# A change to a kernel

A Trainium2 kernel in raw Bass. Each change is traced through the code before it is run; then its result is given, and at the end why.

## The inputs

From the reference program:

~~~python
D_MODEL = 1024
BATCH = 1
SEQ = 512
DEPTH = 2
D_MIX = D_MODEL
MLA_HEADS = 4
MLA_NOPE = 128
MLA_ROPE = 64
MLA_V = 128
MLA_Q_RANK = 256
MLA_KV_RANK = 128
MLA_WIDTH = MLA_HEADS * MLA_V
ROPE_BASE = 10000.0
Q_BLOCK = 128
RWKV_WIDTH = D_MIX - MLA_WIDTH
RWKV_HEAD = 64
RWKV_HEADS = RWKV_WIDTH // RWKV_HEAD
DECAY_LORA = 64
AAA_LORA = 64
GATE_LORA = 128
GN_EPS = 64e-5
D_FF = 2816
CONV_W = 3
EPS = 1e-6
MLA_SIZES = (MLA_Q_RANK, MLA_KV_RANK, MLA_ROPE)
RWKV_SIZES = (RWKV_WIDTH, RWKV_WIDTH, RWKV_WIDTH, DECAY_LORA, DECAY_LORA, AAA_LORA, AAA_LORA, GATE_LORA)
MLA_IN = MLA_Q_RANK + MLA_KV_RANK + MLA_ROPE
RWKV_IN = 3 * RWKV_WIDTH + 2 * DECAY_LORA + 2 * AAA_LORA + GATE_LORA
D_IN = MLA_IN + RWKV_IN
kernel_name = 'hybrid_mla_rwkv7_convffn_adaln_encoder'
~~~

The reference program's inputs, by name, type and shape:

~~~text
x: float32 [1, 512, 1024]
c: float32 [1, 1024]
positions: int32 [1, 512]
ada_w: float32 [2, 1024, 6144]
ada_b: float32 [2, 6144]
w_in: float32 [2, 1024, 2368]
mla_q_norm: float32 [2, 256]
mla_w_uq: float32 [2, 256, 768]
mla_kv_norm: float32 [2, 128]
mla_w_ukv: float32 [2, 128, 1024]
mla_out_norm: float32 [2, 512]
rwkv_mu: float32 [2, 2, 1920]
rwkv_w0: float32 [2, 2, 512]
rwkv_w2: float32 [2, 2, 64, 512]
rwkv_a0: float32 [2, 2, 512]
rwkv_a2: float32 [2, 2, 64, 512]
rwkv_g2: float32 [2, 128, 512]
rwkv_k_k: float32 [2, 512]
rwkv_k_a: float32 [2, 512]
rwkv_r_k: float32 [2, 8, 64]
rwkv_gn_g: float32 [2, 512]
rwkv_gn_b: float32 [2, 512]
w_out: float32 [2, 1024, 1024]
ffn_w_up: float32 [2, 1024, 5632]
ffn_conv_w: float32 [2, 3, 2816]
ffn_conv_b: float32 [2, 2816]
ffn_w_down: float32 [2, 2816, 1024]
final_norm: float32 [1024]
~~~

## The kernel

This version passes the check below. Parts that the changes do not touch are left out, as marked.

~~~python
import numpy as np
import concourse.bass as bass
from concourse import mybir
from contextlib import ExitStack
F32 = mybir.dt.float32
F32R = mybir.dt.float32r
I32 = mybir.dt.int32
ALU = mybir.AluOpType
ACT = mybir.ActivationFunctionType
AX = mybir.AxisListType
P = 128
DM, SEQ, DEPTH = 1024, 512, 2
KD = DM // P
HEADS, NOPE, ROPE, VD = 4, 128, 64, 128
QR, KVR = 256, 128
QB = KVR_B = 2
RW = 512
RB = RW // P
# ... lines 19 to 22 left out
NF = FF // P
# ... lines 24 to 35 left out
PRM, _n = {}, 0
for _name, _w in _SIZES:
    PRM[_name] = _n
    _n += _w
NPRM = _n
DRV = {"w0h": 0, "a0h": 8, "ka_h": 16, "ka_c": 20, "r_kh": 24, "mu_c": 28}
NDRV = 43
K_ID, K_ONE, K_BD, K_SWAP, K_CEN, K_GM, K_SCAN, K_FREQ, K_SIGN, K_EPS, K_GNEPS, K_KKEPS, K_HEAD, K_GAIN = (
    0, 128, 256, 384, 512, 640, 896, 1408, 1409, 1410, 1411, 1412, 1413, 1415)
NCST = 1415 + KD
class Steps:
    def __init__(self, sem, names):
        self.sem, self.names, self.turn = sem, names, 0
        self.index = {n: i for i, n in enumerate(names)}
        assert len(self.index) == len(names)
    def one(self, name):
        assert self.names[self.turn % len(self.names)] == name, (name, self.names[self.turn % len(self.names)])
        self.turn += 1
        return 1
    def at(self, name, rnd):
        return (rnd + 1) * len(self.names) + (self.index[name] + 1)
    def before(self, name, rnd):
        return rnd * len(self.names) + (self.index[name] + 1)
def trunk(nc, x, c, pos, cst, prm, tiles, mlp, ada, mlaw, lora, out):
    ctx = ExitStack()
    with ctx:
# ... lines 62 to 67 left out
        def steps(name, names):
            return Steps(ctx.enter_context(nc.semaphore(name)), names)
# ... lines 70 to 83 left out
        CST = sb("constants", NCST)
        PR = sb("params", NPRM)
        DR = sb("derived", NDRV)
        TRIG = sb("cos_sin", 2 * SEQ)
        RING, RING_R = two_names("proj_weights", 3 * KD * P)
        RING_P, RING_H = two_names("proj_weights_hi", 3 * KD * P)
        SQ = sb("squares", 2 * SEQ)
        RS = sb("rstd", 2 * SEQ)
        MODR = sb("mod_raw", 48)
        MOD = sb("mod", 48)
        MIX, MIX_R = two_names("mixer_inputs", NF * SEQ)
        WORK, WORK_R = two_names("work", 24224)
        CACT = sb("c_act", DM)[:, :]
        XL = sb("lane_inverse", 1056)
        PS = [ctx.enter_context(nc.psum_tensor(f"bank{i}", [P, 512], F32)) for i in range(3)]
# ... lines 99 to 104 left out
        at = lambda t, b: t[:, bass.ds(b * SEQ, SEQ)]
        col = lambda t, i: t[:, bass.ds(i, 1)] if not isinstance(i, int) else t[:, i:i + 1]
        ident = CST[:, K_ID:K_ID + P]
        ones = CST[:, K_ONE:K_ONE + P]
        head_ones = CST[:, K_BD:K_BD + P]
        swap = CST[:, K_SWAP:K_SWAP + P]
# ... lines 111 to 113 left out
        k_eps, k_gneps, k_kkeps = CST[:, K_EPS:K_EPS + 1], CST[:, K_GNEPS:K_GNEPS + 1], CST[:, K_KKEPS:K_KKEPS + 1]
        cos, sin = TRIG[:, 0:SEQ], TRIG[:, SEQ:2 * SEQ]
# ... lines 116 to 120 left out
        sq = [SQ[:, i * SEQ:(i + 1) * SEQ] for i in range(2)]
        rs = [RS[:, i * SEQ:(i + 1) * SEQ] for i in range(2)]
        R0, K0, V0, KK0, XW, XA, XG, LORA = 0, 4, 8, 12, 16, 17, 18, 19
        mix = lambda i: MIX[:, i * SEQ:(i + 1) * SEQ]
# ... lines 125 to 130 left out
        MW_IN = [view(WORK, 4096 + i * 2048, 2, KD, P) for i in range(2)]
        MW_L = [view(WORK_R, 4096 + i * 2048, 2, KD, P) for i in range(2)]
        MW_H = [view(Y_R, i * 2048, 2, KD, P) for i in range(2)]
        CV = [WORK[:, 13568 + i * SEQ:13568 + (i + 1) * SEQ] for i in range(2)]
        TH = [WORK[:, 14592 + i * SEQ:14592 + (i + 1) * SEQ] for i in range(2)]
        ADA = [WORK[:, 15872 + i * DM:15872 + (i + 1) * DM] for i in range(2)]
# ... lines 137 to 139 left out
        ADA0 = [WORK[:, 2048 + i * DM:2048 + (i + 1) * DM] for i in range(8)] + [MIX[:, i * DM:(i + 1) * DM] for i in range(8)]
        POS_IN = WORK[:, 13568:14080]
        TANH_C = WORK[:, 14592:15616]
        RAW = view(WORK, 4096, 4, SEQ)
        LAT = view(WORK, 6144, 3, SEQ)
        MW = WORK[:, 7680:8960]
        KPE = [WORK[:, 8960:9472], WORK[:, 13568:14080]]
        o = 9472
        QN = view(WORK, o, 2, SEQ)
        QPR = WORK[:, o + 1024:o + 1536]
        QPE = WORK[:, o + 1536:o + 2048]
# ... lines 151 to 157 stand in the diff
        mi = lambda d, e, c: (2 * d + e) * NCH + c
        ZR = [[view(WORK, 2048 * p + 1024 * d, NCH, 2, C) for d in range(2)] for p in range(2)]
        BK = [[view(WORK, 4096 + 2048 * p + 1024 * d, NCH, 2, C) for d in range(2)] for p in range(2)]
        GR = [view(WORK, 8192, 2, 2, P), view(WORK, 8704, 2, 2, P), view(RS, 512, 2, 2, P)]
        TV = [view(WORK, 9216 + 512 * p, 2, 2, P) for p in range(2)]
        XT = [view(WORK, 10240 + 1024 * p, 2, NCH, C) for p in range(2)]
        XD = view(WORK, 12288, NM, 32)
        X0T = view(WORK, 13312, NM, 32)
        LB = view(WORK, 14336, NM, C)
        LL = WORK[:, 16384:17440]
        LT = WORK[:, 17440:17568]
        XC = WORK[:, 17568:17696]
        XR = WORK[:, 17696:17952]
        LW, AA, PI = [[WORK[:, o + 512 * d:o + 512 * d + 512] for d in range(2)] for o in (17952, 18976, 22048)]
        KDD = LW
        CW, PP = PI, [RING_P[:, 512 * d:512 * d + 512] for d in range(2)]
        LTMP = WORK[:, 20000:22048]
        VBR = [WORK[:, 23072 + 576 * p:23648 + 576 * p] for p in range(2)]
        YS, YQ = sq
# ... lines 177 to 183 left out
        l_rw = view(MIX, LORA * SEQ, RB, 3, P)
        head = [CST[:, K_HEAD + e:K_HEAD + e + 1] for e in range(2)]
# ... lines 186 to 195 left out
        ada0_in = [sem(f"ada0_in{i}") for i in range(4)]
        pos_in, c_in = sem("pos_in"), sem("c_in")
        mla_in, lora_in, out_done = sem("mla_in"), sem("lora_in"), sem("out_done")
        cact_done, mod_kept = sem("cact_done"), sem("mod_kept")
# ... lines 200 to 206 stand in the diff
        nrm_v = steps("nrm_v", ["t0"] + [n for k in range(1, KD) for n in (f"t{k}", f"l{k - 1}")] + [f"l{KD - 1}"])
        spl_a = steps("spl_a", [f"t{k}" for k in range(3)])
        spl_q = steps("spl_q", [f"t{k}" for k in range(3)])
        y_a = steps("y_a", [f"y{k}" for k in range(KD)])
# ... lines 211 to 214 left out
        act_a = steps("act_a", ["h0", "h1"])
        act_v = steps("act_v", ["l0", "l1"])
        lay_v = steps("lay_v", ["modA", "modA1", "w0h", "kah", "kac", "rkh", "mu01", "muc", "modB", "modB1", "modC"])
        in_a = steps("in_a", ["raw0", "raw1", "raw2", "raw3", "xw", "xa", "txw", "xg", "txg"])
# ... lines 219 to 227 stand in the diff
        att_p = ["qA", "qB", "qp", "kA", "kB", "v0", "v1", "perm"]
        for i in range(10):
            if i < 8:
                att_p.append(f"sc{i}")
# ... lines 232 to 235 left out
            if i >= 2:
                att_p.append(f"tr{i - 2}")
                att_a.append(f"pt{i - 2}")
            if i in (6, 9):
                att_p.append(f"pv{i // 9}")
            if i in (7, 9):
                att_v.append(f"o{i // 9}")
        att_a, att_v, att_p = steps("att_a", att_a), steps("att_v", att_v), steps("att_p", att_p)
        on_a = steps("on_a", [f"sq{i}" for i in range(4)] + ["ln", "rs"])
# ... lines 245 to 273 left out
        passed = {"sp": sem("sp_passed"), "pe": sem("pe_passed"), "dve": sem("dve_passed"), "pool": sem("pool_passed")}
# ... lines 275 to 281 left out
        def _(sp):
# ... lines 283 to 285 left out
            sp.dma_start(CST[:, :], cst).then_inc(const_in, 16)
# ... lines 287 to 289 left out
            sp.dma_start(PR[:, :], prm[0]).then_inc(prm_in, 16)
# ... lines 291 to 307 left out
            for l in range(DEPTH):
                if l:
                    sp.wait_ge(up_v.sem, up_v.before("a1", l * (NF // 2)))
                    sp.dma_start(PR[:, :], prm[l]).then_inc(prm_in, 16)
# ... lines 312 to 316 left out
                    load_ada(26)
                for t in range(7):
                    load_tile(l, t)
                    if l == 0 and t >= 5:
# ... lines 321 to 326 stand in the diff
                        sp.dma_start(ring[(7 + i) % 3], tiles[l * NTILE + b * 3 + (7 + i + 3)]).then_inc(
                            ring_in[(7 + i) % 3], 16)
                    if l == 0:
                        load_rest(4 + b)
# ... lines 331 to 338 stand in the diff
                    load_rest(10)
                    load_rest(11)
                    sp.wait_ge(ada_done.sem, ada_done.at("a1", 19))
                    settle(sp, "sp")
                    sp.dma_start(X[:, :].rearrange("p (k t) -> p k t", k=KD), x).then_inc(x_again, 16)
                sp.wait_ge(up_v.sem, up_v.before("a1", l * (NF // 2)))
# ... lines 345 to 398 left out
        def _(pe):
            credit(pe, [tile_done, nrm_p, sta_p, att_p, on_p, ear_p, bon_p, tri_p, lev_p, sc_p, tl_p, up_p, dnw_p, down_p])
            mm = pe.matmul
# ... lines 402 to 479 left out
            def scan_gram(it, s):
# ... lines 481 to 483 left out
                else:
                    pe.wait_ge(sc_v.sem, sc_v.before(f"G{NCH - 1}", it))
# ... lines 486 to 491 left out
            def scan_tokens(it, b, s):
# ... lines 493 to 495 left out
                else:
                    pe.wait_ge(sc_a.sem, sc_a.before(f"T{NCH - 1}", it))
# ... lines 498 to 535 left out
            def scan_update(it, s):
# ... lines 537 to 543 left out
                if s == 0:
                    pe.wait_ge(tl_a.sem, tl_a.before("y", it))
# ... lines 546 to 549 left out
            def tail_centre(it):
                pe.wait_ge(tl_a.sem, tl_a.at("y", it))
                pe.wait_ge(tl_v.sem, tl_v.before("gt", it))
                own(tl_p, mm(PS[5][:, :], centre, YS, start=True, stop=True), "cen")
            def tail_variance(it):
                pe.wait_ge(tl_a.sem, tl_a.at("sq", it))
                own(tl_p, mm(PS[6][:, :], head_ones, YQ, start=True, stop=True), "GV")
            def tail_gate(it, b):
                pe.wait_ge(tl_a.sem, tl_a.at("ln", it))
                own(tl_p, mm(PS[6][:, :], l_rw[:, b, 2, :], mix(XG), start=True, stop=True), "gate")
            def rwkv_round(l, cur, nxt):
                it, new, old = l * RB + cur, l * RB + nxt, l * RB + cur - 1
                scan, build, trail, early = cur >= 0, nxt < RB, cur > 0, nxt + 1 < RB
                for s in range(NCH):
# ... lines 564 to 588 left out
                    if early and s == 4:
                        pe.wait_ge(bon_v.sem, bon_v.at("bon", new))
                        if trail:
                            pe.wait_ge(tl_a.sem, tl_a.at("ln", old))
# ... lines 593 to 609 left out
            def norm_sum(n, k):
                pe.wait_ge(nrm_a.sem, nrm_a.at(f"sq{k}", n))
                mm(PS[7][:, :], ones, sq[k % 2], start=(k == 0), stop=(k == KD - 1)).then_inc(nrm_p.sem, nrm_p.one(f"sum{k}"))
# ... lines 613 to 615 left out
            def products(t, bank, hi, lo, first, last):
                for k in range(first, last):
                    ins = mm3(PS[bank][:, :], ring_h[t % 3][:, k, :], ring_l[t % 3][:, k, :], hi(k), lo(k), k == 0, k == KD - 1)
                if last == KD:
                    ins.then_inc(tile_done.sem, tile_done.one(f"t{t % 3}"))
            def project(l, t, bank, part):
                pe.wait_ge(spl_q.sem, l * NTILE + t + (1 + 3))
                for k in range(KD):
                    part(k)
                    products(t, bank, hhk, hlk, k, k + 1)
# ... lines 626 to 630 left out
            for l in range(DEPTH):
                norm_sums(2 * l)
                pe.wait_ge(spl_q.sem, l * NTILE + 2 + 3)
                for k in range(KD):
                    pe.wait_ge(nrm_v.sem, nrm_v.at(f"l{k}", 2 * l))
                    for t in range(2):
                        last = mm3(PS[t][:, :], ring_h[t][:, k, :], ring_l[t][:, k, :], hhk(k), hlk(k), k == 0, k == KD - 1)
                        if k == KD - 1:
# ... lines 639 to 644 stand in the diff
                        pe.wait_ge(spl_q.sem, l * NTILE + b * 3 + (t + 1 + 3))
                        pe.wait_ge(in_v.sem, in_v.at(("xw2", "xa2", "xg2")[i], l))
                        pe.wait_ge(rkv_v.sem, rkv_v.before(("r2", "k2", "v2")[i], l * RB + b))
# ... lines 648 to 660 stand in the diff
                    wkv = MW[:, 768:1280]
                    pe.wait_ge(mla_in, (it + 1) * 16)
                    pe.wait_ge(sta_v.sem, sta_v.at("kvn", l))
                    pe.wait_ge(sta_a.sem, sta_a.at("ln5", l))
                    pe.wait_ge(att_v.sem, att_v.before("o1", it))
                    pe.wait_ge(att_a.sem, att_a.before("pt7", it))
                    for j, name in enumerate(("qA", "qB", "qp")):
                        for k in range(2):
                            last = mm(PS[j][:, :], wq[:, k, j * P:(j + 1) * P], LAT[:, k, :], start=(k == 0), stop=(k == 1))
                        last.then_inc(att_p.sem, att_p.one(name))
                    for j, name in enumerate(("kA", "kB")):
                        mm(PS[3 + j][:, :], wkv[:, j * P:(j + 1) * P], LAT[:, 2, :], start=True,
                           stop=True).then_inc(att_p.sem, att_p.one(name))
                    for j in range(2):
                        for u in range(2):
                            tb = 2 * j + u
                            last = mm(PS[5 + j][:, u * 256:(u + 1) * 256], LAT[:, 2, tb * P:(tb + 1) * P], wkv[:, 256:512],
                                      start=True, stop=True)
                        last.then_inc(att_p.sem, att_p.one(f"v{j}"))
                    pe.wait_ge(att_a.sem, att_a.at("qp", it))
                    mm(PS[7][:, :], swap, QPR, start=True, stop=True).then_inc(att_p.sem, att_p.one("perm"))
                    pe.wait_ge(att_v.sem, att_v.at("rp3", it))
                    pe.wait_ge(att_a.sem, att_a.at("qB", it))
                    for i in range(10):
                        if i < 8:
                            e, qb = divmod(i, 4)
                            bank = PS[(0, 1, 7)[i % 3]]
# ... lines 688 to 690 left out
                            mm(bank[:, :], QPE[:, qb * P:(qb + 1) * P], KPE[e], start=False,
                               stop=True).then_inc(att_p.sem, att_p.one(f"sc{i}"))
                        if i >= 2:
# ... lines 694 to 699 left out
                            last.then_inc(att_p.sem, att_p.one(f"tr{j}"))
                        if i in (6, 9):
# ... lines 702 to 706 left out
                            last.then_inc(att_p.sem, att_p.one(f"pv{e}"))
                for i in range(4):
                    pe.wait_ge(on_a.sem, on_a.at(f"sq{i}", l))
                    mm(PS[6][:, :], ones, sq[i % 2], start=(i == 0), stop=(i == 3)).then_inc(on_p.sem, on_p.one(f"s{i}"))
                pe.wait_ge(on_a.sem, on_a.at("rs", l))
# ... lines 712 to 739 left out
                def up_tile(i, q):
                    pe.wait_ge(up_v.sem, up_v.before(f"a{q}", l * (NF // 2) + i))
# ... lines 742 to 747 left out
                pe.wait_ge(up_v.sem, up_v.before("a0", l * (NF // 2)))
# ... lines 749 to 782 left out
        def _(act):
# ... lines 784 to 786 left out
            F(TANH_C, CACT, ACT.Tanh, scale=0.5).then_inc(pro_a.sem, pro_a.one("tanh"))
            act.wait_ge(const_in, 16)
            act.wait_ge(x_in, 16)
            def trig():
                act.wait_ge(pro_v.sem, pro_v.at("s15", 0))
                F(sin, sin, ACT.Sin).then_inc(pro_a.sem, pro_a.one("sin"))
                F(cos, cos, ACT.Sin).then_inc(pro_a.sem, pro_a.one("cos"))
            def logs_next():
                F(spare, k_eps, ACT.Ln)
# ... lines 796 to 804 left out
            def square(n, k):
# ... lines 806 to 808 left out
                F(sq[k % 2], xk(k), ACT.Square).then_inc(nrm_a.sem, nrm_a.one(f"sq{k}"))
            def norm(n, h=True, first=0, last_but_one=lambda: None, second_half=lambda: None, before_rows=lambda: None):
# ... lines 811 to 818 left out
                F(rs[0], PS[7][:, :], ACT.Ln, bias=k_eps, scale=1.0 / DM).then_inc(nrm_a.sem, nrm_a.one("ln"))
                act.wait_ge(nrm_a.sem, nrm_a.at("ln", n))
# ... lines 821 to 824 left out
                for k in range(KD):
                    act.wait_ge(nrm_v.sem, nrm_v.at(f"t{k}", n))
                    F(hhk(k), hk(k), ACT.Identity, bias=MOD[:, h + k:h + k + 1]).then_inc(nrm_a.sem, nrm_a.one(f"h{k}"))
            def own(s, ins, name):
                ins.then_inc(s.sem, s.one(name))
            def early_decay(it, b):
                act.wait_ge(bon_p.sem, bon_p.before("BON", it))
# ... lines 832 to 851 left out
            def backward_values(it, b):
                act.wait_ge(sc_p.sem, sc_p.before(f"K{NCH - 1}", max(it - 1, 0)))
# ... lines 854 to 871 left out
            def diagonal(it, q):
                src = XD[32 * q:32 * q + 32].rearrange("p (d e c) t -> p e d c t", d=2, e=2)[:, 1]
# ... lines 874 to 903 left out
            def tail_take(it):
                act.wait_ge(sc_p.sem, sc_p.at("Y", it))
                act.wait_ge(tl_p.sem, tl_p.before("cen", it))
# ... lines 907 to 917 left out
            def tail_scale(it):
                act.wait_ge(tl_a.sem, tl_a.at("ln", it))
# ... lines 920 to 970 left out
            def scaled(bank, dst, j):
                return F(dst, PS[bank][:, :], ACT.Identity, scale=col(DR, DRV["mu_c"] + j))
            for l in range(DEPTH):
# ... lines 974 to 980 left out
                    first_two()
                    norm(2 * l, 0)
                for j in range(4):
# ... lines 984 to 989 stand in the diff
                    split_tile(l, j + 6)
                    act.wait_ge(tile_done.sem, l * NTILE + (4 + j + 1 + 3))
                    scaled(4 + j, mix((XW, XA, XG)[j]), j).then_inc(in_a.sem, in_a.one(name))
                    if j == 1:
                        act.wait_ge(in_v.sem, in_v.at("xw2", l))
                        F(mix(XW), mix(XW), ACT.Tanh).then_inc(in_a.sem, in_a.one("txw"))
# ... lines 996 to 1034 stand in the diff
                            if i >= 3:
                                act.wait_ge(att_p.sem, att_p.at(f"tr{i - 3}", it))
                            F(PB[i % 3], PS[(0, 1, 7)[i % 3]][:, :], ACT.Exp, bias=nmax[:, i:i + 1],
                              accum_out=rsum[:, i:i + 1]).then_inc(att_a.sem, att_a.one(f"ex{i}"))
                        if i >= 2:
                            j = i - 2
                            e, qb = divmod(j, 4)
                            act.wait_ge(att_p.sem, att_p.at(f"tr{j}", it))
                            F(PTb[e][:, :, qb * P:(qb + 1) * P], PS[2 + j % 2][:, :].rearrange("p (a b) -> p a b", a=4),
                              ACT.Identity).then_inc(att_a.sem, att_a.one(f"pt{j}"))
                logs_next()
                for i in range(4):
# ... lines 1047 to 1049 left out
                    F(sq[i % 2], yk(i), ACT.Square).then_inc(on_a.sem, on_a.one(f"sq{i}"))
                act.wait_ge(on_p.sem, on_p.at("s3", l))
                F(rs[0], PS[6][:, :], ACT.Ln, bias=k_eps, scale=1.0 / (HEADS * VD)).then_inc(on_a.sem, on_a.one("ln"))
                act.wait_ge(on_a.sem, on_a.at("ln", l))
                F(rs[1], rs[0], ACT.Exp, scale=-0.5).then_inc(on_a.sem, on_a.one("rs"))
# ... lines 1055 to 1084 left out
                with act.Fori(0, NF // 2) as i:
                    it = l * (NF // 2) + i
                    for q in range(2):
# ... lines 1088 to 1092 left out
                        act.wait_ge(up_v.sem, up_v.before(f"s{q}", it))
                        F(CV[q], PS[2 * q][:, :], ACT.Identity, bias=col(PR, i * 2 + (PRM["conv_b"] + q)),
                          scale=col(PR, i * 2 + (PRM["conv_w"] + NF + q))).then_inc(up_a.sem, up_a.one(f"cv{q}"))
                        act.wait_ge(up_v.sem, up_v.at(f"c2{q}", it))
                        act.wait_ge(up_v.sem, up_v.before(f"a{q}", it))
                        F(TH[q], CV[q], ACT.Tanh, scale=0.5).then_inc(up_a.sem, up_a.one(f"th{q}"))
                def split_acts(w, q):
                    for j in range(2):
                        F(ACT_H[q][:, j, :], MIX[:, bass.ds(w * (2 * SEQ) + j * SEQ, SEQ)], ACT.Identity).then_inc(
# ... lines 1102 to 1117 left out
        def _(dve):
            credit(dve, [x_ready, ada_done, pro_v, nrm_v, lay_v, in_v, rkv_v, sta_v, att_v, on_v, pre_v, bon_v, inv_v, sc_v, tl_v, up_v, y_v, msp_v, act_v])
            TSC, TTT, STT = dve.tensor_scalar, dve.tensor_tensor, dve.scalar_tensor_tensor
# ... lines 1121 to 1124 left out
            STT(CACT, TANH_C, 1.0, CACT, ALU.add, ALU.mult).then_inc(cact_done, 1)
            dve.wait_ge(cact_done, 1)
            def ada_cols(j, rnd, slots=ADA):
                if not (isinstance(rnd, int) and rnd == 0):
                    dve.wait_ge(mod_kept, rnd)
                for u in range(2):
                    if slots is ADA:
                        dve.wait_ge(ada_in[u], (rnd - 19) * 16)
                    dve.tensor_tensor_reduce(out=slots[u], in0=slots[u], in1=CACT, scale=0.5, scalar=0.0, op0=ALU.mult,
                                             op1=ALU.add, accum_out=dots[:, u:u + 1]).then_inc(ada_done.sem, ada_done.one(f"a{u}"))
                dve.wait_ge(ada_done.sem, ada_done.at("a1", rnd))
                dve.tensor_copy(MODR[:, bass.ds(j, 2)] if not isinstance(j, int) else MODR[:, j:j + 2], dots[:, :]).then_inc(
                    mod_kept, 1)
            def ada_rest(n):
                dve.wait_ge(adax_in[n % 2], (n // 2 + 1) * 32)
                ada_cols(16 + 2 * n, 8 + n, ADAX[n % 2])
# ... lines 1141 to 1146 left out
            def angles():
# ... lines 1148 to 1155 left out
                def pro(ins):
                    ins.then_inc(pro_v.sem, pro_v.one(f"s{n[0]}"))
                    dve.wait_ge(pro_v.sem, pro_v.at(f"s{n[0]}", 0))
# ... lines 1159 to 1162 left out
                for dst, quarter in ((sin, 0.0), (cos, 0.25)):
# ... lines 1164 to 1169 left out
                    if quarter:
                        TSC(dst, dst, float(np.pi / 2), limit, ALU.add, ALU.min).then_inc(pro_v.sem, pro_v.one("s14"))
                        dve.wait_ge(pro_v.sem, pro_v.at("s14", 0))
                        TSC(dst, dst, -limit, None, ALU.max).then_inc(pro_v.sem, pro_v.one("s15"))
# ... lines 1174 to 1177 left out
            def lanes_ready():
                dve.memset(XL[:, :], 0.0).then_inc(lane_v, 1)
                dve.wait_ge(lane_v, 1)
                dve.tensor_copy(XL[:, :].rearrange("p (a x) -> p a x", x=33)[:, :, 0], ones[:, 0:32]).then_inc(lane_v, 1)
# ... lines 1182 to 1282 left out
            def inverse_out(it):
                dve.wait_ge(lev_p.sem, lev_p.before("Z1", it))
                dve.wait_ge(lev_a.sem, lev_a.before("D1", it))
# ... lines 1286 to 1288 left out
            def diagonal(it, q):
                dve.wait_ge(inv_v.sem, inv_v.at("out", it))
                src = XD[32 * q:32 * q + 32].rearrange("p (d e c) t -> p e d c t", d=2, e=2)[:, 0]
# ... lines 1292 to 1300 left out
            def tail_norm(it, b):
                dve.wait_ge(tl_p.sem, tl_p.at("gate", it))
                dve.wait_ge(tl_a.sem, tl_a.at("rs", it))
# ... lines 1304 to 1308 left out
            def y_rest(l, k):
                dve.wait_ge(y_a.sem, y_a.at(f"y{k}", l))
                TTT(ylk(k), yk(k), plain(yhk(k)), ALU.subtract).then_inc(y_v.sem, y_v.one(f"y{k}"))
# ... lines 1312 to 1372 left out
            def norm_rows(n, sc, sh):
                def rest(k):
                    dve.wait_ge(nrm_a.sem, nrm_a.at(f"h{k}", n))
                    STT(hlk(k), hk(k), MOD[:, sh + k:sh + k + 1], plain(hhk(k)), ALU.add, ALU.subtract).then_inc(
                        nrm_v.sem, nrm_v.one(f"l{k}"))
                dve.wait_ge(nrm_a.sem, nrm_a.at("rstd", n))
                for k in range(KD):
                    STT(hk(k), xk(k), MOD[:, sc + k:sc + k + 1], rs[1], ALU.mult, ALU.mult).then_inc(nrm_v.sem, nrm_v.one(f"t{k}"))
# ... lines 1381 to 1383 left out
            def rest_mlp(l, u, q):
                dve.wait_ge(msp_a.sem, msp_a.at("h1", l * NMLP + u))
                TTT(MW_L[q][:, 1], MW_IN[q][:, 1], plain(MW_H[q][:, 1]), ALU.subtract).then_inc(msp_v.sem, msp_v.one("l1"))
            def shift(bank, dst, j, s, a, b, rnd):
                STT(dst[:, 1:SEQ], PS[bank][:, 0:SEQ - 1], col(PR, j + PRM["mu0"]), dst[:, 1:SEQ], ALU.mult, ALU.add).then_inc(s.sem, s.one(a))
                dve.wait_ge(s.sem, s.at(a, rnd))
                return STT(dst[:, 0:SEQ - 1], PS[bank][:, 1:SEQ], col(PR, j + PRM["mu1"]), dst[:, 0:SEQ - 1], ALU.mult, ALU.add)
            for l in range(DEPTH):
# ... lines 1392 to 1398 left out
                lay(TTT(MOD[:, 0:16], MODR[:, 0:16], PR[:, 0:16], ALU.add), "modA")
                lay(TSC(MOD[:, 8:16], MOD[:, 8:16], 1.0, None, ALU.add), "modA1")
                lay(TSC(dcol("w0h", 16), pcol("w0", 16), 0.5, None, ALU.mult), "w0h")
                lay(TSC(dcol("ka_h", 4), pcol("k_a", 4), 0.5, None, ALU.mult), "kah")
                lay(TSC(dcol("ka_c", 4), pcol("k_a", 4), -0.5, 1.0, ALU.mult, ALU.add), "kac")
                lay(TSC(dcol("r_kh", 4), pcol("r_k", 4), 0.5, None, ALU.mult), "rkh")
                lay(TTT(dcol("mu_c", 15), pcol("mu0", 15), pcol("mu1", 15), ALU.add), "mu01")
                lay(TSC(dcol("mu_c", 15), dcol("mu_c", 15), -1.0, 1.0, ALU.mult, ALU.add), "muc")
# ... lines 1407 to 1410 left out
                for j, name in enumerate(("xw", "xa", "xg")):
                    dve.wait_ge(in_a.sem, in_a.at(name, l))
                    shift(4 + j, mix((XW, XA, XG)[j]), j, in_v, f"{name}1", f"{name}2", l).then_inc(in_v.sem, in_v.one(f"{name}2"))
                    if l == 0:
                        ada_rest(j)
                    elif j < 2:
                        ada_cols(44 + 2 * j, l * 24 + (22 + j))
                dve.wait_ge(in_a.sem, in_a.at("txg", l))
# ... lines 1419 to 1446 stand in the diff
                        sta_v.sem, sta_v.one(f"qn{k}"))
                dve.wait_ge(sta_a.sem, sta_a.at("rs1", l))
# ... lines 1449 to 1459 stand in the diff
                    for j in range(2):
                        dve.wait_ge(att_p.sem, att_p.at(f"v{j}", it))
                        dve.tensor_copy(VT_A[:, 2 * j:2 * j + 2, :], PS[5 + j][:, :].rearrange("p (a b) -> p a b", a=2)).then_inc(
                            att_v.sem, att_v.one(f"v{j}"))
                    dve.wait_ge(att_p.sem, att_p.at("perm", it))
                    dve.wait_ge(att_a.sem, att_a.at("qp", it))
                    TTT(KT1, QPR, cos, ALU.mult).then_inc(att_v.sem, att_v.one("rp1"))
                    TTT(KT2, PS[7][:, :], sin, ALU.mult).then_inc(att_v.sem, att_v.one("rp2"))
                    dve.wait_ge(att_v.sem, att_v.at("rp2", it))
                    TTT(QPE, KT1, KT2, ALU.add).then_inc(att_v.sem, att_v.one("rp3"))
                    for i in range(10):
                        if i < 8:
                            dve.wait_ge(att_p.sem, att_p.at(f"sc{i}", it))
                            dve.tensor_reduce(nmax[:, i:i + 1], PS[(0, 1, 7)[i % 3]][:, :], AX.X, ALU.max).then_inc(
# ... lines 1474 to 1479 stand in the diff
                            dve.reciprocal(rsum[:, j:i], rsum[:, j:i]).then_inc(att_v.sem, att_v.one(f"rc{j}"))
                            dve.wait_ge(att_v.sem, att_v.at(f"rc{j}", it))
                            TSC(PB[j % 3], PB[j % 3], rsum[:, j:i], None, ALU.mult).then_inc(att_v.sem, att_v.one(f"pn{j}"))
                        if i in (7, 9):
                            e = i // 9
                            dve.wait_ge(att_p.sem, att_p.at(f"pv{e}", it))
                            dve.tensor_copy(Y[:, bass.ds(hp * (2 * SEQ) + e * SEQ, SEQ)], PS[4 + e][:, :]).then_inc(
                                att_v.sem, att_v.one(f"o{e}"))
                    if l == 0:
                        ada_rest(8 + 2 * hp)
                        ada_rest(9 + 2 * hp)
                dve.wait_ge(on_a.sem, on_a.at("rs", l))
                for i in range(4):
                    STT(yk(i), yk(i), PR[:, PRM["out_gain"] + i:PRM["out_gain"] + i + 1], rs[1], ALU.mult, ALU.mult).then_inc(
# ... lines 1494 to 1498 left out
                lay(TTT(MOD[:, 16:40], MODR[:, 16:40], PR[:, 16:40], ALU.add), "modB")
# ... lines 1500 to 1514 left out
                for m in range(KD):
                    dve.wait_ge(tile_done.sem, l * NTILE + (NPROJ + m + 1 + 3))
                    STT(xk(m), PS[OUT_BANK[m % 4]][:, :], MOD[:, 16 + m:17 + m], xk(m), ALU.mult, ALU.add).then_inc(x_ready.sem, x_ready.one(f"x{m}"))
                rest_mlp(l, 0, 0)
                norm_rows(2 * l + 1, 32, 24)
                def up_tiles(first, count, ada_from):
                    with dve.Fori(0, count) as i:
                        it = l * (NF // 2) + i + first
                        for q in range(2):
                            rest_mlp(l, i * 2 + (2 * first + q + 1), 1 - q)
                            dve.wait_ge(up_a.sem, up_a.at(f"cv{q}", it))
                            STT(CV[q][:, 1:SEQ], PS[2 * q][:, 0:SEQ - 1], col(PR, i * 2 + (PRM["conv_w"] + 2 * first + q)),
                                CV[q][:, 1:SEQ], ALU.mult, ALU.add).then_inc(up_v.sem, up_v.one(f"c1{q}"))
                            dve.wait_ge(up_v.sem, up_v.at(f"c1{q}", it))
                            STT(CV[q][:, 0:SEQ - 1], PS[2 * q][:, 1:SEQ], col(PR, i * 2 + (PRM["conv_w"] + 2 * NF + 2 * first + q)),
                                CV[q][:, 0:SEQ - 1], ALU.mult, ALU.add).then_inc(up_v.sem, up_v.one(f"c2{q}"))
# ... lines 1531 to 1533 left out
                            STT(TH[q], TH[q], 1.0, CV[q], ALU.add, ALU.mult).then_inc(up_v.sem, up_v.one(f"s{q}"))
# ... lines 1535 to 1548 left out
                def rest_acts(w, q):
                    for j in range(2):
                        block, rest = (t[:, bass.ds(w * (2 * SEQ) + j * SEQ, SEQ)] for t in (MIX, MIX_R))
                        dve.wait_ge(act_a.sem, act_a.at(f"h{j}", l * NDN + w))
                        TTT(rest, block, plain(ACT_H[q][:, j, :]), ALU.subtract).then_inc(act_v.sem, act_v.one(f"l{j}"))
# ... lines 1554 to 1564 left out
                for m in range(KD):
                    dve.wait_ge(down_p.sem, down_p.at(f"m{m}", l))
                    STT(xk(m), PS[DN_BANK[m]][:, :], MOD[:, 40 + m:41 + m], xk(m), ALU.mult, ALU.add).then_inc(
                        x_ready.sem, x_ready.one(f"x{m}"))
            dve.wait_ge(nrm_a.sem, nrm_a.at("rstd", 2 * DEPTH))
            for k in range(KD):
                STT(xk(k), xk(k), CST[:, K_GAIN + k:K_GAIN + k + 1], rs[1], ALU.mult, ALU.mult).then_inc(
                    x_ready.sem, x_ready.one(f"x{k}"))
        @block.gpsimd
        def _(pool):
# ... lines 1575 to 1583 left out
            for l in range(DEPTH):
# ... lines 1585 to 1587 left out
                pool.wait_ge(att_p.sem, att_p.at("pv1", l * 2 + 1))
# ... lines 1589 to 1619 left out
def kernel(**inputs):
# ... lines 1621 to 1628 left out
    prm, tiles, mlp, ada, mlaw, lora = [], [], [], [], [], []
    base = 448
    for l in range(DEPTH):
        win = a["w_in"][l]
        kpe = np.concatenate([win[:, :384], win[:, 384:448], win[:, 384:448], win[:, base + 1536:]], axis=1)
        rkv = win[:, base:base + 1536]
# ... lines 1635 to 1645 left out
        for hp in range(2):
# ... lines 1647 to 1675 left out
~~~

## The check

Each version is built for the chip and then run in the instruction-level simulator with its race detector on. The run must end, and the outputs must be finite and agree with the reference within bounds. A version can fail by a data race, a semaphore race, a deadlock, NaN or inf, wrong values, a read of memory that it has not written, or a refusal by the build. The simulator fills memory that was never written with NaN and refuses most reads of bytes that still belong to an earlier tile. The race detector takes semaphore waits and drains, with what follows from them, as order. Queue order serves between TensorE's matmuls and transposes, except in the row-tile case below; on another engine it does not order a compute instruction's write after an earlier compute instruction's read, whatever the distance. It also counts as data races, when nothing orders them, two engines on one PSUM bank and 32-partition quadrant, reads included; two matmuls from different row tiles of one tiling mode into one bank and quadrant; and two Pool instructions in which different Q7 cores both read or both write the same 16 partitions, the cores being counted from each operand's start partition. A wait on an engine's compute instruction covers its earlier compute instructions. Most reads of SBUF or PSUM bytes last written under another tensor's name are refused, padding included.

## Change 1, to the kernel above

~~~diff
--- before.py
+++ after.py
@@ -151,7 +151,9 @@
         KN = view(WORK, o + 2048, 2, SEQ)
         VT_A = view(WORK, o + 3072, 4, 2 * P)
         PB = [WORK[:, 0:512], WORK[:, 512:1024], WORK[:, 14080:14592]]
-        LOGS = [WORK[:, o + SEQ * i:o + SEQ * i + SEQ] for i in range(6)]
+        EARLY1, EARLY2 = WORK[:, 14080:14592], WORK[:, 14592:15104]
+        LOGS = rs + [WORK[:, 14592:15104], WORK[:, 15104:15616]] + rs
+        SQ_STAT = sq + [LAT[:, 2, :]]
         PTb = [view(WORK, 17920 - 2048 * (1 - e) , 4, SEQ) for e in range(2)]
         KT1 = WORK[:, 0:512]
         KT2 = WORK[:, 512:1024]
@@ -200,7 +202,7 @@
         x_ready = steps("x_ready", [f"x{k}" for k in range(KD)])
         tile_done = steps("tile_done", [f"t{k}" for k in range(3)])
         ada_done = steps("ada_done", ["a0", "a1"])
-        pro_v = steps("pro_v", [f"s{i}" for i in range(16)])
+        pro_v = steps("pro_v", [f"s{i}" for i in range(17)])
         pro_a = steps("pro_a", ["tanh", "sin", "cos"])
         nrm_a = steps("nrm_a", [f"sq{k}" for k in range(KD)] + ["ln", "rstd"] + [f"h{k}" for k in range(KD)])
         nrm_p = steps("nrm_p", [f"sum{k}" for k in range(KD)])
@@ -219,9 +221,10 @@
         in_v = steps("in_v", ["xw1", "xw2", "xa1", "xa2", "xg1", "xg2", "sxg"])
         rkv_a = steps("rkv_a", ["r", "k", "v"])
         rkv_v = steps("rkv_v", ["r1", "r2", "k1", "k2", "v1", "v2"])
-        sta_p = steps("sta_p", [f"s{i}" for i in range(7)] + ["perm"])
-        sta_a = steps("sta_a", [f"sq{i}" for i in range(7)] + [f"{w}{i}" for w in ("ln", "rs") for i in range(6)])
-        sta_v = steps("sta_v", [f"kk{b}" for b in range(4)] + ["kp1", "kp2", "kp3", "kpm0", "kpm1", "qn0", "qn1", "kvn"]
+        sta_p = steps("sta_p", ["s0", "s1", "s2", "perm"] + [f"s{i}" for i in range(3, 7)])
+        sta_a = steps("sta_a", ["sq0", "sq1", "sq2", "ln0", "ln1", "rs0", "rs1"] + [n for b in range(RB) for n in (f"sq{3 + b}", f"ln{2 + b}")]
+                      + [f"rs{2 + b}" for b in range(RB)])
+        sta_v = steps("sta_v", ["kp1", "kp2", "kp3", "kpm0", "kpm1", "qn0", "qn1", "kvn"] + [f"kk{b}" for b in range(4)]
                       + [f"kkn{b}" for b in range(4)])
         att_a = ["qA", "qB", "qp"]
         att_v = ["kA", "kB", "v0", "v1", "rp1", "rp2", "rp3"]
@@ -321,6 +324,8 @@
                         load_rest(t - 3)
                     if l and t == 5:
                         load_ada(27)
+                sp.wait_ge(att_p.sem, att_p.before("v1", l * 2))
+                sp.dma_start(MW, mlaw[l, 0]).then_inc(mla_in, 16)
                 for b in range(RB):
                     for i in range(3):
                         sp.wait_ge(tile_done.sem, l * NTILE + b * 3 + (7 + i + 4))
@@ -331,8 +336,9 @@
                 if l == 0:
                     load_rest(8)
                 for hp in range(HEADS // 2):
-                    sp.wait_ge(att_p.sem, att_p.before("v1", l * 2 + hp))
-                    sp.dma_start(MW, mlaw[l, hp]).then_inc(mla_in, 16)
+                    if hp:
+                        sp.wait_ge(att_p.sem, att_p.before("v1", l * 2 + hp))
+                        sp.dma_start(MW, mlaw[l, hp]).then_inc(mla_in, 16)
                     if l == 0 and hp == 0:
                         load_rest(9)
                 if l == 0:
@@ -639,6 +645,11 @@
                             last.then_inc(tile_done.sem, tile_done.one(f"t{t}"))
                 for t in range(2, 7):
                     project(l, t, t, lambda k: None)
+                for i in range(3):
+                    pe.wait_ge(sta_a.sem, sta_a.at(f"sq{i}", l))
+                    mm(PS[i // 2][:, :], ones, SQ_STAT[i], start=(i != 1), stop=(i != 0)).then_inc(sta_p.sem, sta_p.one(f"s{i}"))
+                pe.wait_ge(in_a.sem, in_a.at("raw3", l))
+                mm(PS[2][:, :], swap, RAW[:, 3, :], start=True, stop=True).then_inc(sta_p.sem, sta_p.one("perm"))
                 for b in range(RB):
                     for i in range(3):
                         t, bank = 7 + i, 4 + i
@@ -648,13 +659,11 @@
                         for k in range(KD):
                             last = mm3(PS[bank][:, :], ring_h[t % 3][:, k, :], ring_l[t % 3][:, k, :], hhk(k), hlk(k), k == 0, k == KD - 1)
                         last.then_inc(tile_done.sem, tile_done.one(f"t{t % 3}"))
+                    pe.wait_ge(sta_a.sem, sta_a.at(f"sq{3 + b}", l))
+                    if b == 2:
+                        pe.wait_ge(sta_v.sem, sta_v.at("kp2", l))
+                    mm(PS[b][:, :], head_ones, sq[b % 2], start=True, stop=True).then_inc(sta_p.sem, sta_p.one(f"s{3 + b}"))
                 pe.wait_ge(rkv_v.sem, rkv_v.at("v2", l * RB + RB - 1))
-                for i in range(7):
-                    pe.wait_ge(sta_a.sem, sta_a.at(f"sq{i}", l))
-                    bank = (0, 0, 1, 2, 3, 4, 5)[i]
-                    mm(PS[bank][:, :], ones if i < 3 else head_ones, sq[i % 2], start=(i != 1),
-                       stop=(i != 0)).then_inc(sta_p.sem, sta_p.one(f"s{i}"))
-                mm(PS[6][:, :], swap, RAW[:, 3, :], start=True, stop=True).then_inc(sta_p.sem, sta_p.one("perm"))
                 for hp in range(HEADS // 2):
                     it = l * 2 + hp
                     wq = MW[:, 0:768].rearrange("p (c n) -> p c n", c=2)
@@ -984,6 +993,9 @@
                     split_tile(l, j + 2)
                     act.wait_ge(tile_done.sem, l * NTILE + (j + 1 + 3))
                     F(RAW[:, j, :], PS[j][:, :], ACT.Identity).then_inc(in_a.sem, in_a.one(f"raw{j}"))
+                for i in range(3):
+                    act.wait_ge(in_a.sem, in_a.at(f"raw{i}", l))
+                    F(SQ_STAT[i], RAW[:, i, :], ACT.Square).then_inc(sta_a.sem, sta_a.one(f"sq{i}"))
                 if l == 0:
                     trig()
                 for j, name in enumerate(("xw", "xa", "xg")):
@@ -996,39 +1008,37 @@
                     if j == 2:
                         act.wait_ge(in_v.sem, in_v.at("xg2", l))
                         F(mix(XG), mix(XG), ACT.Tanh, scale=0.5).then_inc(in_a.sem, in_a.one("txg"))
+                for i in range(2):
+                    act.wait_ge(sta_p.sem, sta_p.at(f"s{i + 1}", l))
+                    F(LOGS[i], PS[i][:, :], ACT.Ln, bias=k_eps, scale=(1.0 / QR, 1.0 / KVR)[i]).then_inc(sta_a.sem, sta_a.one(f"ln{i}"))
+                for i in range(2):
+                    act.wait_ge(sta_a.sem, sta_a.at(f"ln{i}", l))
+                    F(LOGS[i], LOGS[i], ACT.Exp, scale=-0.5).then_inc(sta_a.sem, sta_a.one(f"rs{i}"))
                 for b in range(RB):
                     for i, name in enumerate("rkv"):
                         s = (9 + i) % 3
                         act.wait_ge(ring_in[s], (l * (NTILE // 3) + b + ((9 + i) // 3 + 1)) * 16)
                         F(ring_h[s], ring[s], ACT.Identity).then_inc(spl_a.sem, spl_a.one(f"t{s}"))
+                        if i == 2:
+                            act.wait_ge(sta_v.sem, sta_v.at(f"kk{b}", l))
+                            act.wait_ge(sta_p.sem, sta_p.at(f"s{1 + b}" if b >= 2 else "s1", l))
+                            F(sq[b % 2], mix(KK0 + b), ACT.Square).then_inc(sta_a.sem, sta_a.one(f"sq{3 + b}"))
                         act.wait_ge(tile_done.sem, l * NTILE + b * 3 + (7 + i + 1 + 3))
                         scaled(4 + i, MIX[:, bass.ds(b * SEQ + 4 * i * SEQ, SEQ)], b * 3 + (3 + i)).then_inc(rkv_a.sem, rkv_a.one(name))
-                logs_next()
-                for i in range(7):
-                    if i >= 2:
-                        act.wait_ge(sta_p.sem, sta_p.at(f"s{i - 2}", l))
-                    if i < 3:
-                        if i == 0:
-                            act.wait_ge(in_a.sem, in_a.at("txg", l))
-                        src = RAW[:, i, :]
-                    else:
-                        act.wait_ge(sta_v.sem, sta_v.at(f"kk{i - 3}", l))
-                        src = mix(KK0 + i - 3)
-                    F(sq[i % 2], src, ACT.Square).then_inc(sta_a.sem, sta_a.one(f"sq{i}"))
-                for i in range(6):
-                    act.wait_ge(sta_p.sem, sta_p.at(f"s{i + 1}", l))
-                    F(LOGS[i], PS[i][:, :], ACT.Ln, bias=k_eps if i < 2 else k_kkeps,
-                      scale=(1.0 / QR, 1.0 / KVR, 1, 1, 1, 1)[i]).then_inc(sta_a.sem, sta_a.one(f"ln{i}"))
-                for i in range(6):
-                    act.wait_ge(sta_a.sem, sta_a.at(f"ln{i}", l))
-                    F(LOGS[i], LOGS[i], ACT.Exp, scale=-0.5).then_inc(sta_a.sem, sta_a.one(f"rs{i}"))
+                    act.wait_ge(sta_p.sem, sta_p.at(f"s{3 + b}", l))
+                    if b >= 2:
+                        act.wait_ge(sta_v.sem, sta_v.at("kvn", l))
+                    F(LOGS[2 + b], PS[b][:, :], ACT.Ln, bias=k_kkeps, scale=1).then_inc(sta_a.sem, sta_a.one(f"ln{2 + b}"))
                 for hp in range(HEADS // 2):
                     it = l * 2 + hp
-                    act.wait_ge(sta_v.sem, sta_v.at("kkn3", l))
                     act.wait_ge(att_p.sem, att_p.before("pv1", it))
                     for j, (name, dst) in enumerate((("qA", QN[:, 0, :]), ("qB", QN[:, 1, :]), ("qp", QPR))):
                         act.wait_ge(att_p.sem, att_p.at(name, it))
                         F(dst, PS[j][:, :], ACT.Identity, scale=SCALE).then_inc(att_a.sem, att_a.one(name))
+                    if hp == 0:
+                        for i in range(2, 6):
+                            act.wait_ge(sta_a.sem, sta_a.at(f"ln{i}", l))
+                            F(LOGS[i], LOGS[i], ACT.Exp, scale=-0.5).then_inc(sta_a.sem, sta_a.one(f"rs{i}"))
                     for i in range(10):
                         if i < 8:
                             act.wait_ge(att_v.sem, att_v.at(f"nm{i}", it))
@@ -1419,28 +1429,16 @@
                 TSC(mix(XG), mix(XG), 1.0, 0.5, ALU.add, ALU.mult).then_inc(in_v.sem, in_v.one("sxg"))
                 if l == 0:
                     dve.wait_ge(pro_a.sem, pro_a.at("cos", 0))
-                    TSC(sin, sin, CST[:, K_SIGN:K_SIGN + 1], None, ALU.mult)
-                for b in range(RB):
-                    for i, name in enumerate("rkv"):
-                        dve.wait_ge(rkv_a.sem, rkv_a.at(name, l * RB + b))
-                        shift(4 + i, MIX[:, bass.ds(b * SEQ + 4 * i * SEQ, SEQ)], b * 3 + (3 + i), rkv_v, f"{name}1", f"{name}2",
-                              l * RB + b).then_inc(rkv_v.sem, rkv_v.one(f"{name}2"))
-                    if l == 0:
-                        ada_rest(3 + b)
-                if l == 0:
-                    ada_rest(7)
-                dve.wait_ge(rkv_v.sem, rkv_v.at("v2", l * RB + RB - 1))
-                for b in range(RB):
-                    TSC(mix(KK0 + b), mix(K0 + b), PR[:, PRM["k_k"] + b:PRM["k_k"] + b + 1], None, ALU.mult).then_inc(
-                        sta_v.sem, sta_v.one(f"kk{b}"))
+                    TSC(sin, sin, CST[:, K_SIGN:K_SIGN + 1], None, ALU.mult).then_inc(pro_v.sem, pro_v.one("s16"))
+                    dve.wait_ge(pro_v.sem, pro_v.at("s16", 0))
                 dve.wait_ge(sta_p.sem, sta_p.at("perm", l))
-                TTT(KT1, RAW[:, 3, :], cos, ALU.mult).then_inc(sta_v.sem, sta_v.one("kp1"))
-                TTT(KT2, PS[6][:, :], sin, ALU.mult).then_inc(sta_v.sem, sta_v.one("kp2"))
+                TTT(EARLY1, RAW[:, 3, :], cos, ALU.mult).then_inc(sta_v.sem, sta_v.one("kp1"))
+                TTT(EARLY2, PS[2][:, :], sin, ALU.mult).then_inc(sta_v.sem, sta_v.one("kp2"))
                 dve.wait_ge(sta_v.sem, sta_v.at("kp2", l))
-                TTT(KT1, KT1, KT2, ALU.add).then_inc(sta_v.sem, sta_v.one("kp3"))
+                TTT(EARLY1, EARLY1, EARLY2, ALU.add).then_inc(sta_v.sem, sta_v.one("kp3"))
                 dve.wait_ge(sta_v.sem, sta_v.at("kp3", l))
                 for e in range(2):
-                    TSC(KPE[e], KT1, head[e], None, ALU.mult).then_inc(sta_v.sem, sta_v.one(f"kpm{e}"))
+                    TSC(KPE[e], EARLY1, head[e], None, ALU.mult).then_inc(sta_v.sem, sta_v.one(f"kpm{e}"))
                 dve.wait_ge(sta_a.sem, sta_a.at("rs0", l))
                 for k in range(2):
                     STT(LAT[:, k, :], RAW[:, k, :], PR[:, PRM["q_gain"] + k:PRM["q_gain"] + k + 1], LOGS[0], ALU.mult, ALU.mult).then_inc(
@@ -1449,11 +1447,20 @@
                 STT(LAT[:, 2, :], RAW[:, 2, :], PR[:, PRM["kv_gain"]:PRM["kv_gain"] + 1], LOGS[1], ALU.mult, ALU.mult).then_inc(
                     sta_v.sem, sta_v.one("kvn"))
                 for b in range(RB):
-                    dve.wait_ge(sta_a.sem, sta_a.at(f"rs{2 + b}", l))
-                    TTT(mix(KK0 + b), mix(KK0 + b), LOGS[2 + b], ALU.mult).then_inc(sta_v.sem, sta_v.one(f"kkn{b}"))
+                    for i, name in enumerate("rkv"):
+                        dve.wait_ge(rkv_a.sem, rkv_a.at(name, l * RB + b))
+                        shift(4 + i, MIX[:, bass.ds(b * SEQ + 4 * i * SEQ, SEQ)], b * 3 + (3 + i), rkv_v, f"{name}1", f"{name}2",
+                              l * RB + b).then_inc(rkv_v.sem, rkv_v.one(f"{name}2"))
+                        if i == 1:
+                            dve.wait_ge(rkv_v.sem, rkv_v.at("k2", l * RB + b))
+                            TSC(mix(KK0 + b), mix(K0 + b), PR[:, PRM["k_k"] + b:PRM["k_k"] + b + 1], None, ALU.mult).then_inc(
+                                sta_v.sem, sta_v.one(f"kk{b}"))
+                    if l == 0:
+                        ada_rest(3 + b)
+                if l == 0:
+                    ada_rest(7)
                 for hp in range(HEADS // 2):
                     it = l * 2 + hp
-                    dve.wait_ge(sta_v.sem, sta_v.at("kkn3", l))
                     for j, name in enumerate(("kA", "kB")):
                         dve.wait_ge(att_p.sem, att_p.at(name, it))
                         dve.tensor_copy(KN[:, j, :], PS[3 + j][:, :]).then_inc(att_v.sem, att_v.one(name))
@@ -1474,6 +1481,9 @@
                                 att_v.sem, att_v.one(f"mx{i}"))
                             dve.wait_ge(att_v.sem, att_v.at(f"mx{i}", it))
                             TSC(nmax[:, i:i + 1], nmax[:, i:i + 1], -1.0, None, ALU.mult).then_inc(att_v.sem, att_v.one(f"nm{i}"))
+                        if hp == 0 and 2 <= i < 6:
+                            dve.wait_ge(sta_a.sem, sta_a.at(f"rs{i}", l))
+                            TTT(mix(KK0 + i - 2), mix(KK0 + i - 2), LOGS[i], ALU.mult).then_inc(sta_v.sem, sta_v.one(f"kkn{i - 2}"))
                         if 1 <= i < 9:
                             j = i - 1
                             dve.wait_ge(att_a.sem, att_a.at(f"ex{j}", it))
~~~

### Trace

1. Hunks in order.
 - Names: `EARLY1` = WORK 14080:14592, `EARLY2` = 14592:15104. `LOGS` = rs0, rs1, WORK 14592:15104, 15104:15616, rs0, rs1. `SQ_STAT` = sq0, sq1, LAT[2] (WORK 7168:7680).
 - Steps: `pro_v` has 17 names; `sta_p`, `sta_a` and `sta_v` are reordered.
 - SP: the hp=0 load of `MW` (7680:8960) moves ahead of the rkv loop.
 - PE: s0..s2 (PS0, PS0, PS1) and perm (PS2) go before the rkv loop; s3..s6 (PS0..PS3) go inside it, one per b. The old block after it goes.
 - ACT: sq0..sq2 after raw3, ln0/ln1/rs0/rs1 after txg, sq3+b and ln2+b inside the loop, rs2..rs5 after qp at hp=0; `logs_next()` and the `kkn3` wait go.
 - DVE: the rotation and latent scaling come first, then rkv with kk inside; kkn moves into the score loop of hp=0; `kkn3` wait gone.

2. Do the name orders match issue? ACT issues sq0,sq1,sq2,ln0,ln1,rs0,rs1, then sq3,ln2,sq4,ln3,sq5,ln4,sq6,ln5, then rs2..rs5: equal to the list, 19 names as before. PE issues s0,s1,s2,perm,s3..s6: equal. DVE issues kp1..kp3,kpm0,kpm1,qn0,qn1,kvn,kk0..kk3,kkn0..kkn3: equal. `pro_v` s16 is issued once, at l=0; its wait is 17+17=34, and s15 is 33, one below. The asserts in `one` hold.

3. Sums 0..2. ACT writes sq0, sq1 and 7168:7680 after raw3, waiting for `raw{i}`. The old readers of sq were the norm sums, which precede the norm's Ln. PE waits `sq{i}`, and that wait covers ACT's earlier reads raw0..raw3 of PS0..PS3. s0 has start=True, stop=False and s1 start=False, stop=True, both in PS0; s2 is start and stop in PS1. Perm waits `raw3` and uses PS2. No other group opens in PS0 between.

4. LAT[2] is read by PE as s2 and then overwritten by kvn. DVE waits `rs1`, which follows ln1, which waits `s2`. Ordered. The matmul reads it under WORK, the name ACT wrote.

5. Does `LOGS[0]`/`LOGS[1]` hit a live rs? The norm's rs1 is read by DVE's t-steps; ACT has since waited `xg2` on DVE, which is later. DVE reads LOGS[0] after rs0 and LOGS[1] after rs1. Closed by those waits.

6. Rotation at l=0. `TSC(sin, ...)` now stands right before kp2. DVE's pipeline flush does not make a same-engine read-after-write safe, by the Trainium skill's page on VectorE; here `dve.wait_ge(... "s16")` stands between. kp3 waits kp2, kpm waits kp3. PS2 is read at kp2 after perm; the next PS2 write is s5, guarded by `if b == 2: ... "kp2"`.

7. Loop b=0. ACT: tile 9 split, tile 7 scaled (r); tile 10 split, tile 8 scaled (k); tile 11 split, then a wait for kk0. DVE reaches kk0 after k2 of b=0, behind kvn; kvn needs rs1, already issued by ACT. ACT then waits s1 and overwrites sq0, whose reader s0 is earlier on PE. It then waits for tile 9, whose split was done at i=0. PE does tiles 7, 8, 9, then waits sq3, which ACT issued before its tile 9 wait. No cycle.

8. PS0 at s3: its reader ln0 precedes sq3 on ACT, so the `sq3` wait covers it. PS1 at s4 likewise; PS3 at s6 had raw3. ln2 writes 14592:15104, which kp3 read; ACT waited kk0, later than kp3 in DVE order.

9. b=1: sq1 is overwritten after `s1`, its own reader. b=2: waits s3, the reader of sq0. b=3: waits s4, the reader of sq1. ln4 goes to rs0 after `kvn`, so DVE's last use of LOGS[0] is past; ln5 to rs1 likewise. LOGS[2] and [3] are disjoint from PB[2] (14080:14592) and from PTb[0], which starts at 15872.

10. SP. Is MW free so early? LAT ends at 7680 and KPE[0] starts at 8960, so the live neighbours stay outside. At l=0 slots 5 and 6 of ADA0 cover 7168:9216; the seven `load_tile` calls come first, and if they recycle three ring slots their waits follow the first norm and so those reads. The body of `load_tile` is left out. At l=1, `before("v1", 2)` covers the previous attention; scan and MLP uses of 7680:8960 precede layer 1's tiles. `mla_in` goes 16, 32, 48, 64 as PE expects.

11. Does a projection operand occupy the early targets? The lines for hhk and hlk are left out. RAW (4096:6144) was already written during projections. The MLP, which also needs both h copies, uses 4096:8192 and from 13568 up. Base 9472 with 4096 columns ends exactly at 13568, and the change moves LOGS away from 9472 and KT away from 0:1024. That fits live data at 0:4096 and 9472:13568, which the early writes avoid; the printed lines do not prove it.

12. ADAX is also left out. It is loaded while attention runs, so it should avoid attention buffers; 14592:15616 was not one of them before, a small open risk. 19968:24064 would hold its four slots. TANH_C in 14592:15616 is read only for CACT at the start.

13. Attention, hp=0. PE keeps waits `v2`, `kvn` and `ln5`, so ACT's reads of PS0..PS3 and DVE's of PS4..PS6 are done. With `kkn3` gone, QN (9472 on) and KN no longer overlap LOGS. ACT waits qA/qB/qp, DVE waits kA/kB. PE cannot write those.

14. kkn at i=2..5: DVE waits rs2..rs5, which ACT issues after qp without waiting on DVE. The in-place write to KK follows ACT's Square and Ln. EARLY1 is PB[2], first written at ex2 after nm2, past kpm. Later Ln to rs0 in the output norm follows ACT's wait on nm7, after kkn3. KT1 at 0:512 is written after att perm, when projection reads are over.

15. DVE at l=0: load_rest(2) and (3) depend at most on rests 0 and 1, run in the xw/xa loop before the perm wait; ada_rest(3+b) still follows v2 of each b. Nothing starves SP.

16. Values: scale 1 and `k_kkeps` for heads, 1/QR and 1/KVR with `k_eps` for the others, as before; removing `logs_next()` drops only a dummy Ln into `spare`.

17. No fault appears in the printed lines. The riskiest new access is the early MW load together with the early writes to LAT and `EARLY2`; for `EARLY2` the kk0 wait closes it against ln2, and the tile-load waits should close MW. The forecast is a pass, with residual doubt about the left-out views.

Verdict before the run: it passes the check (chance of passing: 86 in 100).

### Result

The version passed the check.

## Why change 1 passed

A near version failed with a data race:

~~~text
RaceCondition: Single-core race (core 0)
READ(cos_sin) without proper synchronization with prior op WRITE(cos_sin) which is DVE instruction #109, but this READ is only synchronized with DVE instructions through #106.
Prior Instruction I-9828 : DVE TensorScalarPtr wait:S[pro_a]>=6 out=[dt.float32@cos_sin_set+512:[[1024, 128], [1, 512]]] in=[dt.float32@cos_sin_set+512:[[1024, 128], [1, 512]], dt.float32@constants_set+1409:[[1423, 128], [1, 1]]] op0=AluOpType.mult reverse0=False op1=AluOpType.bypass reverse1=False apply_transpose=False is_tensor_scalar_addr=False is_scalar_tensor_tensor=False is_tensor_tensor_scan=False negate_second_output=False 
[cut]
~~~

From that version to this one:

~~~diff
--- before.py
+++ after.py
@@ -203,5 +203,5 @@
         tile_done = steps("tile_done", [f"t{k}" for k in range(3)])
         ada_done = steps("ada_done", ["a0", "a1"])
-        pro_v = steps("pro_v", [f"s{i}" for i in range(16)])
+        pro_v = steps("pro_v", [f"s{i}" for i in range(17)])
         pro_a = steps("pro_a", ["tanh", "sin", "cos"])
         nrm_a = steps("nrm_a", [f"sq{k}" for k in range(KD)] + ["ln", "rstd"] + [f"h{k}" for k in range(KD)])
@@ -1430,5 +1430,6 @@
                 if l == 0:
                     dve.wait_ge(pro_a.sem, pro_a.at("cos", 0))
-                    TSC(sin, sin, CST[:, K_SIGN:K_SIGN + 1], None, ALU.mult)
+                    TSC(sin, sin, CST[:, K_SIGN:K_SIGN + 1], None, ALU.mult).then_inc(pro_v.sem, pro_v.one("s16"))
+                    dve.wait_ge(pro_v.sem, pro_v.at("s16", 0))
                 dve.wait_ge(sta_p.sem, sta_p.at("perm", l))
                 TTT(EARLY1, RAW[:, 3, :], cos, ALU.mult).then_inc(sta_v.sem, sta_v.one("kp1"))
~~~

The place where this most easily breaks is the rotation at l == 0. The change moves `TTT(EARLY2, PS[2][:, :], sin, ...)` close behind the in-place `TSC(sin, sin, CST[:, K_SIGN:K_SIGN + 1], None, ALU.mult)`. Before the change the four b rounds of `shift` stood between them, with many DVE waits on later DVE increments such as `rkv_v`; a wait on an engine's compute instruction covers its earlier compute instructions, so the sign product was covered.

In this version the product carries `.then_inc(pro_v.sem, pro_v.one("s16"))`, and `dve.wait_ge(pro_v.sem, pro_v.at("s16", 0))` stands before the first reader. The list has 17 names, so that wait is 34.

The near version lacks exactly these. Its message names the write, a DVE TensorScalarPtr on `cos_sin` with `constants_set+1409` (`K_SIGN`) after `wait:S[pro_a]>=6`, as DVE instruction #109, while the read is synchronized only through #106. The message cuts off the reader; likely it is the `sin` operand of kp2.

The deciding rule is that issue order on DVE does not order a read after a write. The message enforces it, and the VectorE page of the Trainium skill reports stale reads measured on trn2 between two consecutive DVE instructions without a semaphore; there one intervening DVE instruction, as kp1 is between the sign product and kp2, removed them. The near version on a chip: not run.

The trace in hindsight. The forecast was right. Step 6 decided it: it set the moved reader beside the write of `sin` and closed it with the s16 wait, though "right before kp2" is inexact, since the perm wait and kp1 stand between; its 34 and 33 in step 2 recount correctly.

Step 7 holds: `kk0` follows k2 and kvn.

In step 12 the count fits, since 19968:24064 is 4096 columns, four slots of 1024; that `ADAX` lies there rests on left-out lines and is a guess. Steps 10, 11 and 15 also lean on left-out bodies (`load_tile`, `hhk`, `load_rest`). The pass settles those doubts for the simulator's check: the early `MW` load, `EARLY2` and the LOGS columns raised no race or wrong value. It settles nothing about a chip.

To carry over. When a change moves a DVE reader closer to an in-place DVE write, list the waits that used to lie between them; if none that covers the write remains, a wait that covers it, such as one on the write's own increment or on a later DVE compute instruction's, or an explicit drain, is needed before the reader.
